# A change to a kernel

A Trainium2 kernel in raw Bass. Each change is traced through the code before it is run; then its result is given, and at the end why.

## The inputs

From the reference program:

~~~python
D_MODEL = 2048
BATCH = 1
SEQ = 256
DEPTH = 2
EXPAND = 2
D_INNER = EXPAND * D_MODEL
CONV_K = 4
EPS = 1e-6
LRU_WIDTH = D_INNER // 2
LRU_BLOCKS = 16
LRU_BLOCK = LRU_WIDTH // LRU_BLOCKS
LRU_C = 8.0
MLSTM_WIDTH = D_INNER - LRU_WIDTH
MLSTM_HEADS = 4
MLSTM_DV = MLSTM_WIDTH // MLSTM_HEADS
MLSTM_DQK = MLSTM_DV // 2
MLSTM_CHUNK = 64
MLSTM_GATE_IN = MLSTM_HEADS * (2 * MLSTM_DQK + MLSTM_DV)
EVEN_IN = LRU_WIDTH + MLSTM_WIDTH + D_INNER
SSD_HEADDIM = 64
SSD_HEADS = D_INNER // SSD_HEADDIM
SSD_GROUPS = 8
SSD_HPG = SSD_HEADS // SSD_GROUPS
SSD_STATE = 128
SSD_CHUNK = 128
SSD_CONV_DIM = D_INNER + 2 * SSD_GROUPS * SSD_STATE
SSD_IN = D_INNER + SSD_CONV_DIM + SSD_HEADS
N_EVEN = (DEPTH + 1) // 2
N_ODD = DEPTH // 2
DEPTH_2 = 1
D_SSM = 1024
SSM_GROUP = 16
N_SSM_GROUPS = D_SSM // SSM_GROUP
SSM_STATE = 64
SSM_DT_MIN = 1e-3
SSM_DT_MAX = 1e-1
GLA_HEADS = 4
GLA_DK = 128
GLA_DV = 256
GLA_GATE_RANK = 16
GLA_GATE_NORM = 16.0
GLA_CHUNK = 32
DIFF_HEADS = 4
def setup_inputs(seed=0):
    out = dict(first_inputs(seed))
    for name, value in second_inputs(seed + 1).items():
        if name != "x":
            out[name + "_2"] = value
    return out
def setup_inputs(seed=0):
    import zlib
    import numpy as np
    out = dict(_drawn_inputs(seed))
    spreads = {}
    factors = {'e_lru_ba': 8.0, 'e_lru_bx': 6.327, 'diff_lam_q1_2': 3.238}
    for name, (base, spread) in spreads.items():
        noise = np.random.default_rng([zlib.crc32(name.encode()), seed]).standard_normal(out[name].shape)
        drawn = base * np.exp(spread * noise) if base else spread * noise
        out[name] = __import__('jax').numpy.asarray(drawn.astype(out[name].dtype))
    for name, factor in factors.items():
        out[name] = (out[name] * factor).astype(out[name].dtype)
    return out
~~~

## The kernel

This version passes the check below. Parts that the changes do not touch are left out, as marked.

~~~python
from collections import namedtuple
from contextlib import ExitStack
import numpy as np
from concourse import mybir
F32 = mybir.dt.float32
F32R = mybir.dt.float32r
ACT = mybir.ActivationFunctionType
ALU = mybir.AluOpType
AX = mybir.AxisListType.X
MUL, ADD, SUB, MAX, MIN = ALU.mult, ALU.add, ALU.subtract, ALU.max, ALU.min
UB = 8
# ... lines 12 to 17 stand in the diff
    ("lru_lam", 16), ("conv_m_w", 64), ("conv_m_b", 16), ("b_if", 1), ("m_norm", 16),
    ("o_norm", 16), ("o_conv_w", 192), ("o_conv_b", 48), ("dt_bias", 1), ("a_log", 1),
    ("d_skip", 32), ("gnorm", 32), ("final_norm", 16), ("norm_mix", 16), ("a_re", 32),
    ("a_im", 32), ("log_dt", 32), ("ssm_d", 8), ("gla_b", 4), ("gla_norm", 2),
# ... lines 22 to 30 left out
SHP = [("ident", 128), ("ones", 128), ("mask", 384), ("gmask", 128), ("creset", 256), ("cmask", 8)]
# ... lines 32 to 37 left out
Tile = namedtuple("Tile", "kind args w c width x form")
Part = namedtuple("Part", "tile ks first last")
Go = namedtuple("Go", "chain args")
End = namedtuple("End", "chain args")
# ... lines 42 to 48 stand in the diff
}
def tile(kind, args, w, c, x="xn", width=128, form="f"):
    return Tile(kind, args, w, c, width, x, form)
def whole(t, kt):
    return Part(t, list(range(kt)), True, True)
def plan():
# ... lines 55 to 57 left out
    for k in range(16):
        if k < 15:
            p.append(Now("norm0", (k + 1,)))
        if k == 15:
            p.append(Now("consts", ()))
            p.append(Now("nend", (0,)))
# ... lines 64 to 107 left out
            p.append(whole(tile("xv", (g, s), "o_w_in", cols_[s]), 16))
# ... lines 109 to 115 left out
            p.append(whole(tile("zs", (g, j), "o_w_in", 512 * g + 128 * j), 16))
# ... lines 117 to 159 left out
        p.append(whole(tile("db", (n,), "diff_w_br_2", 128 * n, "dos"), 8))
# ... lines 161 to 237 left out
class Lane:
    def __init__(self, e, sem, marks):
        self.e, self.sem, self.n, self.marks, self.met = e, sem, 0, marks, {}
    def one(self, *names):
        self.n += 1
        for name in names:
            self.marks[name] = (self.sem, self.n)
        return self.sem, 1
    def note(self, name):
        self.marks[name] = (self.sem, self.n)
    @property
    def last(self):
        return self.sem, self.n
    def wait_ge(self, sem, n):
        if self.met.get(sem.name, 0) < n:
            self.met[sem.name] = n
            self.e.wait_ge(sem, n)
class Dry:
    def _none(self, *args, **kwargs):
# ... lines 257 to 259 left out
class Map:
    def __init__(self, nc, base, end):
        self.nc, self.at, self.end = nc, base, end
    def __call__(self, name, cols, dt=F32, rows=128):
        t = self.nc.alloc_sbuf_tensor_at(name, [rows, cols], dt, offset=self.at)
        self.at += (cols * 4 + 31) // 32 * 32
        assert self.at <= self.end, (name, self.at, self.end)
        return t[:, :]
def v3(ap, a):
# ... lines 269 to 275 stand in the diff
        end = nc.sbuf_usable_end
        fx = Map(nc, base, end)
        RAW = v3(fx("RAW", NRAW * UB * 128), NRAW)
        WH = v3(fx("WH", NW * UB * 128, F32R), NW)
        WL = v3(fx("WL", NW * UB * 128, F32R), NW)
        XN = v3(fx("XN", 16 * 512, F32R), 16)
        CV = fx("CV", NVEC)
        CS = fx("CS", NSHP)
        RSB = fx("RSB", 256)
        SQF = fx("SQ", 1024)
# ... lines 286 to 293 stand in the diff
        YS1 = v3(m("YS1", 32 * 512, F32R), 32)
        OZ = v3(m("OZ", 16 * 256), 16)
        w1 = m.at
# ... lines 297 to 310 left out
        ROWS = [m(f"ROW{i}", 256, rows=4) for i in range(6)]
        ONER = m("ONER", 256, rows=4)
        top_at = (end - 2304) // 32 * 32
        m = Map(nc, top_at, end)
        RC = m("RC", 512, rows=4)
# ... lines 316 to 318 left out
        ZBb = [v3(m(f"ZB{i}", 512), 2) for i in range(2)]
# ... lines 320 to 333 left out
        SPT = [m(f"SPt{i}", 16) for i in range(3)]
        m = Map(nc, XT, end)
        TMP = v3(m("TMP", 512), 2)
# ... lines 337 to 353 stand in the diff
        XP = v3(m("XP", 6 * 259), 6)
        RT = [XV1[0:64, i, :] for i in range(4)]
        ONE64 = XV1[0:64, 4, :]
# ... lines 357 to 366 left out
        DBI = m("DBI", 1024)
# ... lines 368 to 387 left out
        GQ = [m(f"GQ{i}", 256) for i in range(2)]
        GK = [m(f"GK{i}", 256) for i in range(2)]
# ... lines 390 to 397 left out
        ALR = m("ALR", 256, rows=16)
        WG = m("WG", 512, rows=16)
# ... lines 400 to 415 left out
        PS = [ctx.enter_context(nc.psum_tensor(f"ps{i}", [128, 512], F32))[:, :] for i in range(8)]
        def sem(name):
            return ctx.enter_context(nc.semaphore(name))
# ... lines 419 to 425 stand in the diff
        marks = {n: (s, 16) for n, s in dma_in.items()}
        where = {}
        counted = []
        def at(*name):
            return marks[name if name in marks else name[0]] if counted else (sp_none, 0)
        def bank(*user):
            return PS[where[user]] if counted else PS[0]
        def cv(name, c, n=1, rows=slice(0, 128)):
            return CV[rows, VOFF[name] + c:VOFF[name] + c + n]
        def cs(name, n=None, c=0, rows=slice(0, 128)):
            w = dict(SHP)[name]
            return CS[rows, SOFF[name] + c:SOFF[name] + c + (n or w)]
        ident, ones = cs("ident"), cs("ones")
        LAYER = {"e_w_in": 0, "o_w_in": 1, "w_in_2": 2, "ffn_w_up_2": 3}
        def tensor(e):
            pe = Lane(e, pe_done, marks)
            rings = {"main": [0, 1, 2, 3], "side": [4, 5, 6, 7], "y": []}
            turn = {"main": 0, "side": 0, "y": 0}
# ... lines 444 to 446 left out
            def take(ring, *user):
                ids = rings[ring]
                while ids[turn[ring] % len(ids)] in kept:
                    turn[ring] += 1
                b = ids[turn[ring] % len(ids)]
                turn[ring] += 1
                if b in holder:
                    pe.wait_ge(*at("free", *holder[b]))
                holder[b] = user
                where[user] = b
                return PS[b]
            def mm(dst, l, r, start=True, stop=True):
                return pe.e.matmul(dst, l, r, start=start, stop=stop, skip_group_check=True)
            def moving(t, k):
# ... lines 461 to 463 left out
                if t.x == "xc":
                    pe.wait_ge(*at("xc", t.args[0]))
                    return XCS[t.args[0] % 2][:, k, :]
                if t.x == "xm":
                    pe.wait_ge(*at("xmr", t.args[0]))
                    return XMS[t.args[0] % 2][:, k, :]
                if t.x == "lru":
                    pe.wait_ge(*at("xll", t.args[0]))
# ... lines 472 to 493 left out
            def block(t, k, start, stop):
                id_ = (t.kind,) + t.args
                if start:
                    open_[id_] = [take("main", *id_)]
                    if t.form == "t":
                        open_[id_].append(take("main", *id_, "b"))
# ... lines 500 to 514 left out
                        mm(banks[s], xh, h, start, False)
                        mm(banks[s], xh, l, False, False)
                        i = mm(banks[s], xl, h, False, stop)
                    blk[0] += 4
# ... lines 519 to 526 stand in the diff
                if L == 2:
                    pe.wait_ge(*at("sq1", L, 15))
                    mm(take("side", "nsum1", L)[:, 0:256], ones, RS1).then_inc(*pe.one(("nsum1", L)))
            def gate(kt, src):
                if gates_n[0] == 0:
                    take("side", "gates")
                    kept.add(holder_of("gates"))
                    pe.wait_ge(*at("wif"))
                i = mm(PS[holder_of("gates")][0:36, 0:256], WIF[:, kt, :], src, gates_n[0] == 0, gates_n[0] == 31)
# ... lines 536 to 543 left out
            def k_(h, j, s):
# ... lines 545 to 547 left out
            def v(h, j, s):
# ... lines 549 to 552 left out
                if gates_n[0] == 32:
                    i.then_inc(*pe.one(("gates",)))
                b = take("side", "vt", h, j)
                pe.e.transpose(b[:, 0:128], VF[:, j, 0:128], ident)
                pe.e.transpose(b[:, 128:256], VF[:, j, 128:256], ident).then_inc(*pe.one(("vt", h, j)))
            def gates(s):
                if s == 1:
                    kept.discard(holder_of("gates"))
                if s == 3:
# ... lines 562 to 564 left out
                    mm(b[:, 4:8], ROWS[2][:, 128:256], ident[0:4, 0:4]).then_inc(*pe.one(("gt",)))
            def heads(s):
                h, s = divmod(s, 12)
                Q, K, VT = QKV[h]
                if s == 0:
                    b0 = take("side", "at0", h)
                    pe.wait_ge(*at("rc"))
                    mm(b0, ident[0:4, h:h + 1].to_broadcast([4, 128]), RC).then_inc(*pe.one(("at0", h)))
                    b1 = take("side", "at1", h)
# ... lines 574 to 577 left out
                    mm(b1[:, 256:384], K[:, 1, 128:256], Q[:, 1, 128:256], False, True).then_inc(*pe.one(("at1", h)))
                if s == 4:
# ... lines 580 to 583 left out
                    for n in range(2):
                        bn = take("side", "atn", h, n)
# ... lines 586 to 590 left out
                if s == 7:
                    b = take("side", "ats", h)
                    pe.wait_ge(*at("hsq", h))
                    mm(b[:, 0:256], ones, SQ[:, 0, 0:256]).then_inc(*pe.one(("ats", h)))
            def dts(s):
                if s == 4:
                    b = take("side", "dtt")
                    pe.wait_ge(*at("csx"))
                    idn = ident[0:64, 0:64]
                    pe.e.transpose(b[:, 0:64], CSX[:, 0:128], idn)
                    pe.e.transpose(b[:, 64:128], CSX[:, 128:256], idn)
                    pe.e.transpose(b[:, 128:192], DTR[:, 0:128], idn)
                    pe.e.transpose(b[:, 192:256], DTR[:, 128:256], idn).then_inc(*pe.one(("dtt",)))
            def ssd(g, s):
                B_, C_, XS_ = XV[g % 2][:, 0, :], XV[g % 2][:, 1, :], XV[g % 2][:, 2:6, :]
                if s == 0:
                    b = take("side", "cb", g)
                    pe.wait_ge(*at("xvs", g))
                    mm(b[:, 0:256], B_[:, 0:128], C_)
                    mm(b[:, 256:384], B_[:, 128:256], C_[:, 128:256]).then_inc(*pe.one(("cb", g)))
                    for t in range(2):
                        b = take("side", "xt", g, t)
# ... lines 613 to 628 stand in the diff
                    b = PS[holder_of("yb", g, e_ // 4)]
                    c, r, d = 256 * ((e_ % 4) // 2), 64 * (e_ % 2), DB[e_ % 3]
                    pe.wait_ge(*at("msk", g, e_))
# ... lines 632 to 641 stand in the diff
            def rst():
                b = take("side", "rst")
                pe.wait_ge(*at("rs", 2))
                mm(b[:, 0:1], RSB[0:1, 0:128], ones[0:1, 0:1])
                mm(b[:, 1:2], RSB[0:1, 128:256], ones[0:1, 0:1]).then_inc(*pe.one(("rst0",)))
            def ring3():
                rings.update(main=[0, 1, 2], side=[3, 4, 5, 6], y=[7])
            def ring4():
                rings.update(main=[0, 1, 2, 3], side=[4, 5, 6, 7], y=[])
            def s5(s):
                for n, r in s5_tiles(s):
                    ft, q_ = n // 4, n % 4
                    rows = slice(32 * q_, 32 * q_ + 32)
                    if r == 0:
                        b = take("side", "bu", n)
                        pe.wait_ge(*at("us", ft))
                        pe.wait_ge(*at("b1"))
                        pe.wait_ge(*at("b2"))
                        mm(b[:, 0:256], BR[rows, ft, :], US[rows, ft, :])
                        mm(b[:, 256:512], BI[rows, ft, :], US[rows, ft, :]).then_inc(*pe.one(("bu", n)))
                    if r == 6:
                        if q_ == 0:
                            take("y", "sy", ft)
# ... lines 665 to 667 left out
                        mm(b[rows, 0:256], CR[:, n, :], HH[:, 0, :], True, False)
                        mm(b[rows, 0:256], CI[:, n, :], HH[:, 1, :], False, True).then_inc(*pe.one(("sy", n)))
            def dec(h, s):
                if s == 3:
                    b = take("side", "dec", h)
                    pe.wait_ge(*at("wg"))
# ... lines 674 to 717 left out
            def diff(h, s):
                Q, VT = DQ[h % 2], DVT[h // 2]
                if s == 0:
                    for j in range(2):
                        b = take("side", "ds", h, j)
# ... lines 723 to 725 left out
                if s == 3:
                    b = take("side", "dw", h)
                    pe.wait_ge(*at("dsw", h))
                    pe.e.transpose(b[:, 0:128], DS[0][:, 256:384], ident)
                    pe.e.transpose(b[:, 128:256], DS[0][:, 0:128], ident)
                    pe.e.transpose(b[:, 256:384], DS[0][:, 128:256], ident).then_inc(*pe.one(("dw", h)))
                if s == 4:
                    b = take("side", "do", h)
# ... lines 734 to 743 left out
                if s == 6:
                    b = take("side", "dnm", h)
                    pe.wait_ge(*at("dsq", h))
                    mm(b[:, 0:256], ones, SQ[:, 0, 0:256]).then_inc(*pe.one(("dnm", h)))
            def last():
                pe.wait_ge(*at("sq", 4, 15))
                mm(take("side", "nsum", 4)[:, 0:256], ones, RSB).then_inc(*pe.one(("nsum", 4)))
# ... lines 751 to 757 stand in the diff
            act = Lane(e, act_done, marks)
            def fn(dst, src, f, *names, bias=0.0, scale=1.0, accum=None):
                act.wait_ge(*act.last)
                if accum is None:
                    act.e.activation(dst, src, f, bias=bias, scale=scale).then_inc(*act.one(*names))
                else:
                    act.e.activation(dst, src, f, bias=bias, scale=scale, accum_out=accum).then_inc(*act.one(*names))
            def unit(u):
                for w in range(u + NW - 1 if u else 0, min(u + NW, NUNITS)):
# ... lines 767 to 769 left out
                    act.e.activation(WH[:, w % NW, :], RAW[:, w % NRAW, :], ACT.Copy).then_inc(*act.one(("wh", w)))
# ... lines 771 to 777 left out
            def norm_tile(L, k, x, tmp):
# ... lines 779 to 782 left out
                fn(XN[:, k, 0:256], tmp[:, k % 2, :], ACT.Copy, ("xh", L, k))
# ... lines 784 to 786 left out
            def rsqrt(dst, src, n, *names):
                fn(dst, src, ACT.Ln, bias=EPSC, scale=1.0 / n)
                fn(dst, dst, ACT.Exp, *names, scale=-0.5)
            def nend(L):
# ... lines 791 to 805 left out
            def k_(h, j, s):
                if s == 0:
                    act.wait_ge(*at("tile", "k", h, j))
                    fn(QKV[h][1][:, j, :], bank("k", h, j)[:, 0:256], ACT.Copy, ("kd", h, j), ("free", "k", h, j),
                       scale=0.0625)
# ... lines 811 to 818 left out
            def gates(s):
                GI, FX, L1, L2, L3, GC = ROWS
                if s == 0:
                    act.wait_ge(*at("gates"))
                    fn(GI, bank("gates")[0:4, 0:256], ACT.Identity, bias=cv("b_if", 0, rows=slice(0, 4)))
                    fn(FX, bank("gates")[32:36, 0:256], ACT.Identity, ("gfx",), ("free", "gates"),
                       bias=cv("b_if", 0, rows=slice(32, 36)))
# ... lines 826 to 861 left out
            def ix(j, s):
                act.wait_ge(*at("tile", "ix", j))
                fn(IB[:, j % 2, :], bank("ix", j)[:, 0:256], ACT.Sigmoid, ("ixd", j), ("free", "ix", j),
                   bias=cv("lru_bx", j))
            def tail(p, s):
# ... lines 867 to 883 left out
            def heads(s):
# ... lines 885 to 890 left out
                if s == 2:
                    act.wait_ge(*at("ebm", h))
                    fn(EB[:, 0:256], EB[:, 0:256], ACT.Exp, bias=AT[:, h:h + 1])
                    fn(EB[:, 256:384], EB[:, 256:384], ACT.Exp, ("ebe", h), bias=AT[:, 4 + h:5 + h])
# ... lines 895 to 901 left out
                if s == 9:
                    act.wait_ge(*at("hn", h))
                    fn(YS1[:, 16 + 4 * h:20 + 4 * h, 0:256], HB, ACT.Copy, ("yhh", h))
            def eo(n, s):
                norm_tile(1, n, X, TMP)
            def dts(s):
                if s == 0:
                    act.wait_ge(*at("dtb"))
                    fn(RT[1], RT[0], ACT.Abs)
                    fn(RT[1], RT[1], ACT.Exp, ("dt1",), scale=-1.0)
                    fn(EA, cv("a_log", 0, rows=slice(0, 64)), ACT.Exp, ("ea",))
                if s == 1:
                    act.wait_ge(*at("dt2"))
                    fn(DTR, RT[2], ACT.Ln, ("dt3",))
            def xv(g, s_, s):
                if s_ == 5:
                    act.wait_ge(*at("xvc", g))
                    fn(XV[g % 2], XV[g % 2], ACT.Silu, ("xvs", g))
            def zs(g, j, s):
                if j == 3:
# ... lines 922 to 951 stand in the diff
                norm_tile(2, n, X, TMP)
            def s5c(s):
                lr, dt, mag, th, r, s1, c1, den, fr_, fi_ = P1
                if s == 0:
                    act.wait_ge(*at("tile", "u", 0))
                    fn(dt, cv("log_dt", 0, 32), ACT.Exp, ("sdt",))
                if s == 1:
                    act.wait_ge(*at("smag"))
                    fn(mag, mag, ACT.Exp, ("smg",))
                if s == 2:
                    act.wait_ge(*at("sth"))
                    fn(s1, th, ACT.Sin)
                    fn(c1, th, ACT.Sin, ("ssin",), scale=0.5)
            def gv(n, s):
                act.wait_ge(*at("tile", "gv", n))
                act.wait_ge(*at("rst"))
                fn(GVT[n][:, 0, :], bank("gv", n), ACT.Copy, ("free", "gv", n), scale=RST[:, 0:1])
                fn(GVT[n][:, 1, :], bank("gv", n, "b"), ACT.Copy, ("gvt", n), ("free", "gv", n, "b"), scale=RST[:, 1:2])
            def dv(n, s):
                act.wait_ge(*at("tile", "dv", n))
                fn(DVT[n][:, 0, :], bank("dv", n), ACT.Copy, ("free", "dv", n), scale=RST[:, 0:1])
                fn(DVT[n][:, 1, :], bank("dv", n, "b"), ACT.Copy, ("dvt", n), ("free", "dv", n, "b"), scale=RST[:, 1:2])
            def dec(h, s):
                GE1, DL = GE1s[h % 2], DLs[h % 2]
                if s == 4:
# ... lines 977 to 981 left out
                    fn(GE1, bank("dec", h)[:, 0:256], ACT.Identity, ("free", "dec", h), bias=cv("gla_b", h))
# ... lines 983 to 992 left out
            def gla(h, s):
# ... lines 994 to 996 left out
                if s == 2:
# ... lines 998 to 1001 left out
                    for c in range(7):
                        fn(KTM[:, c, :], b[:, 128 * (c // 4):128 * (c // 4) + 128], ACT.Copy, ("ktm", h),
                           scale=cs("cmask", 1, c % 4))
# ... lines 1005 to 1082 left out
            def last():
# ... lines 1084 to 1086 left out
            act.wait_ge(*at("cv"))
            act.wait_ge(*at("cs"))
# ... lines 1089 to 1094 left out
        def vector(e):
            dve = Lane(e, dve_done, marks)
            def tt(dst, a, b, op, *names):
                dve.wait_ge(*dve.last)
                dve.e.tensor_tensor(dst, a, b, op).then_inc(*dve.one(*names))
            def ts(dst, a, s1, s2, o0, o1, *names):
                dve.wait_ge(*dve.last)
                if s2 is None:
                    dve.e.tensor_scalar(dst, a, s1, None, o0).then_inc(*dve.one(*names))
                else:
                    dve.e.tensor_scalar(dst, a, s1, s2, o0, o1).then_inc(*dve.one(*names))
            def stt(dst, a, s, b, o0, o1, *names):
                dve.wait_ge(*dve.last)
                dve.e.scalar_tensor_tensor(out=dst, in0=a, scalar=s, in1=b, op0=o0, op1=o1).then_inc(*dve.one(*names))
            def copy(dst, src, *names):
                dve.wait_ge(*dve.last)
                dve.e.tensor_copy(dst, src).then_inc(*dve.one(*names))
            def fill(dst, x, *names):
                dve.wait_ge(*dve.last)
                dve.e.memset(dst, x).then_inc(*dve.one(*names))
            def recip(dst, src, *names):
                dve.wait_ge(*dve.last)
                dve.e.reciprocal(dst, src).then_inc(*dve.one(*names))
            def scan(dst, a, b, init, o0, o1, *names):
                dve.wait_ge(*dve.last)
                dve.e.tensor_tensor_scan(dst, a, b, init, o0, o1).then_inc(*dve.one(*names))
            def rmax(dst, src, *names):
                dve.wait_ge(*dve.last)
# ... lines 1123 to 1133 left out
            def evac(dst, L, *id_, more=(), rows=slice(0, 128)):
                dve.wait_ge(*at("tile", *id_))
                dve.wait_ge(*at("rs", L))
                tt(dst, bank(*id_)[rows, 0:256], RSB[rows, :], MUL, ("free",) + id_, *more)
            def conv(dst, src, w, b, taps, *names):
                ts(dst, src[:, taps - 1:taps + 255], w(taps - 1), b, MUL, ADD)
                for t in range(taps - 2, -1, -1):
                    stt(dst, src[:, t:t + 256], w(t), dst, MUL, ADD, *(names if t == 0 else ()))
# ... lines 1142 to 1144 left out
            def norm_tile(L, k, x, tmp, w):
                t = tmp[:, k % 2, :]
                if L == 2:
                    ts(t, x[:, k, :], cv("final_norm", k), None, MUL, None, ("xf", L, k))
                    dve.wait_ge(*at("sq1r", L, k))
                    ts(t, t, cv(w, k), None, MUL, None, ("xw", L, k))
                else:
                    ts(t, x[:, k, :], cv(w, k), None, MUL, None, ("xw", L, k))
# ... lines 1153 to 1159 left out
            def softplus_mid(t1, t2):
                ts(t2, t1, 1.0, None, ADD, None)
            def softplus_end(dst, x, t1, t2, *names):
                ts(t2, t2, -1.0, 1e-30, ADD, ADD)
                recip(t2, t2)
                stt(dst, dst, 1e-30, t2, ADD, MUL)
# ... lines 1166 to 1173 stand in the diff
                    if h == 0:
                        for i in range(2):
                            if j == 0:
# ... lines 1177 to 1182 left out
                    conv(XMC[:, j, :], XMP[p][:, j, :], lambda t: cv("conv_m_w", 16 * t + c), cv("conv_m_b", c), 4,
# ... lines 1184 to 1189 left out
            def q(h, j, s):
                if s == 0:
                    dve.wait_ge(*at("tile", "q", h, j))
                    copy(QKV[h][0][:, j, :], bank("q", h, j)[:, 0:256], ("qd", h, j), ("free", "q", h, j))
            def v(h, j, s):
                if s == 0:
# ... lines 1196 to 1198 left out
                    copy(VF[:, j, :], bank("v", h, j)[:, 0:256], ("vf", h, j), ("free", "v", h, j))
            def gates(s):
# ... lines 1201 to 1222 left out
            def z(j, s):
                if s == 0:
                    evac(ZQ[:, j % 4, :], 0, "z", j, more=[("zq", j)])
                if s == 1 and j % 4 == 3:
                    dve.wait_ge(*at("zs", j // 4))
# ... lines 1228 to 1255 left out
            def tail(p, s):
# ... lines 1257 to 1274 left out
            def heads(s):
# ... lines 1276 to 1287 left out
                if s == 5:
# ... lines 1289 to 1295 left out
                    for n in range(2):
                        dve.wait_ge(*at("atn", h, n))
                        tt(HB[:, 2 * n:2 * n + 2, :], v3(bank("atn", h, n), 2), DN.unsqueeze(1).to_broadcast([128, 2, 256]),
                           MUL, ("hb", h), ("free", "atn", h, n))
                if s == 9:
                    dve.wait_ge(*at("rsh", h))
                    for j in range(4):
                        stt(HB[:, j, :], HB[:, j, :], cv("m_norm", 4 * h + j), RS2, MUL, MUL)
# ... lines 1304 to 1307 left out
            def project(L, kind, n, load, w):
                dve.wait_ge(*at("tile", kind, n))
                dve.wait_ge(*at(load))
                tt(X[:, n, :], X[:, n, :], bank(kind, n)[:, 0:256], ADD, ("free", kind, n))
                norm_tile(L, n, X, TMP, w)
            def eo(n, s):
                project(1, "eo", n, "x1", "o_norm")
            def dt(s):
                dve.wait_ge(*at("st1"))
                evac(RT[0], 1, "dt", rows=slice(0, 64))
            def dts(s):
                if s == 0:
                    ts(RT[0], RT[0], cv("dt_bias", 0, rows=slice(0, 64)), None, ADD, None, ("dtb",))
                    fill(ONE64, 1.0)
                    fill(XP[:, :, 0:3], 0.0)
                if s == 1:
                    softplus_wait = at("ea")
                    dve.wait_ge(*softplus_wait)
                    ts(RT[2], RT[1], 1.0, None, ADD, None, ("dt2",))
                if s == 2:
                    dve.wait_ge(*at("dt3"))
# ... lines 1329 to 1336 stand in the diff
                    ts(NCST, b[:, 0:128], -1.0, None, MUL, None)
                    copy(DTT, b[:, 128:256], ("dts",), ("free", "dtt"))
            def xv(g, s_, s):
                c = [32 + g, 40 + g, 4 * g, 4 * g + 1, 4 * g + 2, 4 * g + 3][s_]
                evac(XP[:, s_, 3:259], 1, "xv", g, s_)
# ... lines 1342 to 1347 stand in the diff
                if s == 0:
                    if g:
                        dve.wait_ge(*at("ymm", g - 1, 7))
                    dve.wait_ge(*at("dts"))
                    for t in range(2):
                        dve.wait_ge(*at("xt", g, t))
# ... lines 1354 to 1365 stand in the diff
                    for n in range(2):
                        b = bank("yb", g, n)
                        for j in range(2):
                            q_ = 2 * n + j
                            stt(YB[:, q_, :], XS_[:, q_, :], cv("d_skip", 4 * g + q_), b[:, 256 * j:256 * j + 256],
# ... lines 1371 to 1381 stand in the diff
                project(2, "oo", n, "x2", "norm_mix")
            def nend2():
                dve.wait_ge(*at("rsa", 2))
                dve.wait_ge(*at("nsum1", 2))
                copy(RS1, RSB)
# ... lines 1387 to 1390 left out
            def rst():
                dve.wait_ge(*at("rst0"))
                copy(RST, bank("rst")[:, 0:2], ("rst",), ("free", "rst"))
            def nx(s):
                for k in range(4 * s, 4 * s + 4):
                    stt(X[:, k, :], X[:, k, :], cv("final_norm", k), RS1, MUL, MUL, ("nx", s))
            def s5c(s):
                lr, dt, mag, th, r, s1, c1, den, fr_, fi_ = P1
                li = cv("a_im", 0, 32)
                if s == 0:
                    ts(lr, cv("a_re", 0, 32), -1e-4, None, MIN, None)
# ... lines 1402 to 1404 left out
                    ts(r, th, 1.0 / TWO_PI, 12582912.0, MUL, ADD)
                    ts(r, r, -12582912.0, None, ADD, None)
                if s == 1:
                    ts(c1, r, -6.28125, None, MUL, None)
                    tt(th, th, c1, ADD)
                    stt(th, r, -0.0019350051879882812, th, MUL, ADD)
                    stt(th, r, -3.0199160505063e-07, th, MUL, ADD)
                    ts(th, th, 3.1415925, -3.1415925, MIN, MAX, ("sth",))
# ... lines 1413 to 1442 left out
                if s == 6:
                    dve.wait_ge(*at("c1"))
                    dve.wait_ge(*at("c2"))
# ... lines 1446 to 1452 left out
            def u(j, s):
                if j == 2:
                    dve.wait_ge(*at("st2"))
# ... lines 1456 to 1473 left out
            def gla(h, s):
                q_, k_, GE1, DL = GQ[h % 2], GK[h % 2], GE1s[h % 2], DLs[h % 2]
# ... lines 1476 to 1527 left out
            def diff(h, s):
                if s == 1:
                    bias = DBI[:, 256 * h:256 * h + 256]
                    dve.wait_ge(*at("db"))
# ... lines 1532 to 1548 left out
            def s5(s):
                for n, r in s5_tiles(s):
# ... lines 1551 to 1553 left out
                    c2 = cc.unsqueeze(1).to_broadcast([128, 2, 256])
# ... lines 1555 to 1589 left out
            def db(n, s):
                if n == 0:
                    dve.wait_ge(*at("do", 1))
                dve.wait_ge(*at("tile", "db", n))
# ... lines 1594 to 1635 left out
            def last():
# ... lines 1637 to 1640 left out
            dve.wait_ge(*at("cv"))
            dve.wait_ge(*at("cs"))
            walk(lambda t, k, a, b: None, unit, {
                "norm0": norm0, "consts": consts, "xm": xm, "q": q, "v": v, "gates": gates, "z": z, "lru0": lru0,
                "lruc": lruc, "xl": xl, "zl": zl, "tail": tail, "heads": heads, "eo": eo, "dt": dt, "dts": dts, "xv": xv,
                "zs": zs, "ssd": ssd, "oo": oo, "nend2": nend2, "rst": rst, "nx": nx, "s5c": s5c, "u": u, "al": al,
                "gq": gq, "gk": gk, "gr": gr, "dec": dec, "gla": gla, "lam": lam, "dq": dq, "diff": diff, "s5": s5,
                "g12": g12, "gb": gb, "db": db, "g0": g0, "gg": gg, "gl": gl, "wo": wo, "ffn0": ffn0, "up": up, "dn": dn,
                "last": last})
        def gpsimd(e):
            pool = Lane(e, pool_done, marks)
            def tt(dst, a, b, op, *names):
                pool.wait_ge(*pool.last)
                pool.e.tensor_tensor(dst, a, b, op).then_inc(*pool.one(*names))
            def fill(dst, x, *names):
                pool.wait_ge(*pool.last)
# ... lines 1657 to 1670 left out
            def heads(s):
                h, s = divmod(s, 12)
                if s == 5:
# ... lines 1674 to 1680 stand in the diff
                if s == 9:
                    pool.wait_ge(*at("gsqr", h))
                    tt(SQ[:, 0, 0:256], SQ[:, 0, 0:256], SQ[:, 0, 256:512], ADD, ("gsq", h))
# ... lines 1684 to 1687 left out
            def phases(b, r):
# ... lines 1689 to 1700 left out
                Cq = PW[:, 0, l, a].unsqueeze(2).to_broadcast([128, 2, q])
                Sq = PW[:, 1, l, a].unsqueeze(2).to_broadcast([128, 2, q])
# ... lines 1703 to 1710 left out
            def s5(s):
                for n, r in s5_tiles(s):
# ... lines 1713 to 1715 left out
                    if r == 2:
                        pool.wait_ge(*at("bx", n))
                        tt(BS, BS, ss.unsqueeze(1).to_broadcast([128, 2, 256]), MUL, ("bsm", n))
# ... lines 1719 to 1725 left out
            walk(lambda t, k, a, b: None, lambda u: None, {
                "norm0": lambda k: squares(0, k), "eo": lambda n, s: squares(1, n), "oo": lambda n, s: squares(2, n),
                "wo": lambda n, s: squares(3, n), "dn": lambda n, s: squares(4, n), "heads": heads, "ssd": ssd,
                "gla": gla, "diff": diff, "s5": s5})
        def sync(e):
            sp = Lane(e, sp_none, marks)
            def load(dst, src, name):
                sp.e.dma_start(dst, src).then_inc(dma_in[name], 16)
            def raw(w):
                if w < NUNITS:
                    sp.e.dma_start(RAW[:, w % NRAW, :], args["w"][w]).then_inc(raw_in[w % NRAW], 16)
            def unit(u):
                for w in range(u + NW - 2 if u else 0, min(u + NW - 1, NUNITS)):
                    sp.wait_ge(*at("wl", w))
                    raw(w + NRAW)
            def x0(q):
                load(X0[:, 4 * q:4 * q + 4, :], args["x"][:, 4 * q:4 * q + 4, :], f"x0{q}")
            def x1():
                sp.wait_ge(*at("ysh", 3))
                load(X, args["x"], "x1")
# ... lines 1746 to 1751 stand in the diff
                sp.wait_ge(*at("xvc", 7))
                load(X, scratch, "x2")
            def s5l():
                sp.wait_ge(*at("rs", 2))
                load(BR, args["b_re"], "b1")
                load(BI, args["b_im"], "b2")
                load(CRR, args["c_re"], "c1")
                load(CIR, args["c_im"], "c2")
            def st2():
                sp.wait_ge(*at("nx", 3))
                load(scratch, X, "st2")
            def wg():
                sp.wait_ge(*at("cc"))
                load(WG, args["w_gate"], "wg")
            def dbl():
                sp.wait_ge(*at("go", 3))
                load(DBI, args["dbias"], "db")
            def x3():
                sp.wait_ge(*at("zsd"))
                sp.wait_ge(*at("st2"))
                load(X, scratch, "x3")
            def last():
                for i in range(4):
                    sp.wait_ge(*at("fin", i))
                    sp.e.dma_start(out[:, 4 * i:4 * i + 4, :], X[:, 4 * i:4 * i + 4, :]).then_inc(out_done, 16)
                sp.wait_ge(out_done, 64)
            load(CV, args["vec"], "cv")
            x0(0)
            load(CS, args["shp"], "cs")
            load(WIF, args["w_if"], "wif")
            raw(0)
            x0(1)
            x0(2)
            raw(1)
            x0(3)
# ... lines 1787 to 1793 stand in the diff
        block = ctx.enter_context(nc.Block())
        block.tensor(tensor)
        block.scalar(scalar)
# ... lines 1797 to 1857 left out
def host_arrays(I, order):
    I = {k: np.asarray(v) for k, v in I.items()}
    x = np.ascontiguousarray(I["x"][0].T.reshape(16, 128, 256).transpose(1, 0, 2))
    wif = I["e_w_if"][0].reshape(32, 128, 8).transpose(1, 0, 2)
    w_if = np.zeros((128, 32, 36), np.float32)
    w_if[:, :, 0:4] = wif[:, :, 0:4]
    w_if[:, :, 32:36] = wif[:, :, 4:8]
# ... lines 1865 to 1879 left out
           "w_if": (128, 32, 36), "w_gate": (16, 512), "w": (NUNITS, 128, UB * 128),
           "b_re": (128, 8, 128), "b_im": (128, 8, 128), "c_re": (128, 32, 32), "c_im": (128, 32, 32)}
def program(nc):
# ... lines 1883 to 1889 stand in the diff
    nc = _bacc.Bacc("TRN2", target_bir_lowering=False, num_devices=1)
    program(nc)
    arrays = {f"in_{n}": np.ascontiguousarray(a) for n, a in host_arrays(inputs, ORDER).items()}
# ... lines 1893 to 1895 left out
~~~

## The check

Each version is built for the chip and then run in the instruction-level simulator with its race detector on. The run must end, and the outputs must be finite and agree with the reference within bounds. A version can fail by a data race, a semaphore race, a deadlock, NaN or inf, wrong values, a read of memory that it has not written, or a refusal by the build. The simulator fills memory that was never written with NaN and refuses most reads of bytes that still belong to an earlier tile.

## Change 1, to the kernel above

~~~diff
--- before.py
+++ after.py
@@ -12,6 +12,7 @@
 NRAW = 4
 NW = 4
 NEG = -1.0e30
+NCSB = 5
 TWO_PI = 6.283185307179586
 VEC = [
     ("e_norm", 16), ("conv_l_w", 64), ("conv_l_b", 16), ("lru_ba", 16), ("lru_bx", 16),
@@ -42,7 +43,7 @@
 Now = namedtuple("Now", "step args")
 STEPS = {
     "xm": 2, "q": 2, "k": 2, "v": 2, "o": 1, "gates": 5, "z": 2, "lruc": 3, "xl": 2, "zl": 1, "ra": 1, "ix": 1,
-    "tail": 6, "heads": 48, "eo": 1, "dt": 1, "dts": 6, "xv": 1, "zs": 1, "ssd": 17, "oo": 1, "nx": 4,
+    "tail": 6, "heads": 48, "eo": 1, "dt": 1, "dts": 6, "xv": 1, "zs": 1, "ssd": 16, "oo": 1, "nx": 4,
     "s5c": 7, "u": 1, "al": 1, "gv": 1, "gq": 1, "gk": 1, "gr": 1, "dec": 7, "gla": 14, "lam": 3,
     "dv": 1, "dq": 1, "diff": 10, "g12": 1, "gb": 1, "db": 1, "g0": 1, "gg": 1, "gl": 2, "s5": 181, "wo": 1,
     "up": 3, "dn": 1,
@@ -269,7 +270,7 @@
     return ap.rearrange("p (a b) -> p a b", a=a)
 def flat(ap):
     return ap.rearrange("p a b -> p (a b)")
-def build(nc, args, out, scratch):
+def build(nc, args, out, scratch, sums):
     ctx = ExitStack()
     with ctx:
         base = (nc.sbuf_base + 31) // 32 * 32
@@ -286,8 +287,7 @@
         SQ, SQ4 = v3(SQF, 2), v3(SQF, 4)
         RS1 = fx("RS1", 256)
         RST = fx("RST", 2)
-        identr = fx("identr", 128, F32R)
-        maskr = fx("maskr", 384, F32R)
+        TRI = fx("TRI", 384)
         EPSC = fx("epsc", 1)
         R0 = fx.at
         m = Map(nc, R0, end)
@@ -337,17 +337,17 @@
         X = v3(m("X", 16 * 256), 16)
         m = Map(nc, R0, end)
         YS2 = v3(m("YS2", 32 * 512, F32R), 32)
-        CSX = m("CSX", 384, rows=64)
-        DTR = m("DTR", 256, rows=64)
         NCST = m("NCST", 128)
         DTT = m("DTT", 128)
         ZB = v3(m("ZB2", 4 * 256), 4)
+        CSX, DTR = ZB[0:64, 0, :], ZB[0:64, 1, :]
         XDT = v3(m("XDT", 1024), 2)
         CBm = m("CBm", 384)
         DB = [m(f"DB{i}", 384) for i in range(3)]
         YB = v3(m("YB", 1024), 4)
         RS3 = m("RS3", 256)
         XV1 = v3(m("XV1", 6 * 256), 6)
+        CSB = [m(f"CSB{i}", 256) for i in range(NCSB)]
         assert m.at <= XT + 2048
         m = Map(nc, XT + 2048, end)
         XV = [v3(m("XV0", 6 * 256), 6), XV1]
@@ -419,7 +419,8 @@
         pe_done, dve_done, act_done, pool_done = [sem(n) for n in ("pe_done", "dve_done", "act_done", "pool_done")]
         sp_none = sem("sp_none")
         raw_in = [sem(f"raw_in{i}") for i in range(NRAW)]
-        loads = ["cv", "cs", "wif", "x1", "st1", "x2", "st2", "b1", "b2", "c1", "c2", "wg", "db", "x3"]
+        csb_in = [sem(f"csb_in{i}") for i in range(NCSB)]
+        loads = ["cst", "cv", "cs", "wif", "x1", "st1", "x2", "st2", "b1", "b2", "c1", "c2", "wg", "db", "x3"]
         loads += [f"x0{q}" for q in range(4)]
         dma_in = {n: sem(f"in_{n}") for n in loads}
         out_done = sem("out_done")
@@ -519,8 +520,6 @@
                 names = ([("used", u)] if blk[0] % UB == 0 else []) + ([("tile",) + id_] if stop else [])
                 if names:
                     i.then_inc(*pe.one(*names))
-            def consts():
-                pe.wait_ge(*at("maskr"))
             def nend(L):
                 pe.wait_ge(*at("sq", L, 15))
                 mm(take("side", "nsum", L)[:, 0:256], ones, RSB).then_inc(*pe.one(("nsum", L)))
@@ -613,16 +612,8 @@
                         for j in range(4):
                             i = pe.e.transpose(b[:, 128 * j:128 * j + 128], XS_[:, j, 128 * t:128 * t + 128], ident)
                         i.then_inc(*pe.one(("xt", g, t)))
-                if 1 <= s <= 8:
-                    e_ = s - 1
-                    h = 8 * g + e_
-                    b = take("side", "bc", g, e_)
-                    pe.wait_ge(*at("dts"))
-                    mm(b[:, 0:384], identr, maskr, True, False)
-                    mm(b[:, 0:384], ident[0:64, h:h + 1].to_broadcast([64, 128]), CSX, False, True).then_inc(
-                        *pe.one(("bc", g, e_)))
-                if 4 <= s <= 11:
-                    e_ = s - 4
+                if 3 <= s <= 10:
+                    e_ = s - 3
                     if e_ % 4 == 0:
                         take("side", "yb", g, e_ // 4)
                         kept.add(holder_of("yb", g, e_ // 4))
@@ -632,10 +623,10 @@
                     mm(b[r:r + 64, c:c + 256], XDT[:, 0, 64 * e_:64 * e_ + 64], d[:, 0:256], True, False)
                     mm(b[r:r + 64, c + 128:c + 256], XDT[:, 1, 64 * e_:64 * e_ + 64], d[:, 256:384], False,
                        True).then_inc(*pe.one(("ymm", g, e_)))
-                if s == 12:
+                if s == 11:
                     kept.discard(holder_of("yb", g, 0))
                     kept.discard(holder_of("yb", g, 1))
-                if s == 14:
+                if s == 13:
                     b = take("side", "y2s", g)
                     pe.wait_ge(*at("ysq", g))
                     mm(b[:, 0:256], ones, SQ[:, 0, 0:256]).then_inc(*pe.one(("y2s", g)))
@@ -751,7 +742,7 @@
             pe.wait_ge(*at("cv"))
             pe.wait_ge(*at("cs"))
             walk(block, lambda u: None, {
-                "consts": consts, "nend": nend, "q": q, "k": k_, "v": v, "gates": gates, "heads": heads, "dts": dts,
+                "nend": nend, "q": q, "k": k_, "v": v, "gates": gates, "heads": heads, "dts": dts,
                 "ssd": ssd, "rst": rst, "ring3": ring3, "ring4": ring4, "s5": s5, "dec": dec, "gla": gla, "lam": lam,
                 "diff": diff, "last": last})
         def scalar(e):
@@ -922,30 +913,25 @@
                     act.wait_ge(*at("zsr", g))
                     fn(ZB, ZB, ACT.Silu, ("zsd_", g))
             def ssd(g, s):
-                if s == 0:
-                    act.wait_ge(*at("cb", g))
-                    if g:
-                        act.wait_ge(*at("msk", g - 1, 7))
-                    fn(CBm, bank("cb", g)[:, 0:384], ACT.Copy, ("cbm", g), ("free", "cb", g))
-                if 2 <= s <= 9:
-                    e_ = s - 2
-                    h, d, b = 8 * g + e_, DB[e_ % 3], bank("bc", g, e_)
-                    act.wait_ge(*at("bc", g, e_))
+                if 1 <= s <= 8:
+                    e_ = s - 1
+                    h, d = 8 * g + e_, DB[e_ % 3]
+                    b = CSB[h % NCSB]
+                    act.wait_ge(csb_in[h % NCSB], 16 * (h // NCSB + 1))
                     if 8 * g + e_ > 2:
                         p = 8 * g + e_
                         back = [x for x in range(p - 8, p) if x >= 0 and (x % 8) % 3 == e_ % 3][-1]
                         act.wait_ge(*at("ymm", back // 8, back % 8))
-                    fn(d[:, 0:256], b[:, 0:256], ACT.Exp, bias=NCST[:, h:h + 1])
-                    fn(d[:, 256:384], b[:, 256:384], ACT.Exp, ("dec_", g, e_), ("free", "bc", g, e_),
-                       bias=NCST[:, 64 + h:65 + h])
-                if s == 13:
+                    fn(d[:, 0:256], b, ACT.Exp, bias=NCST[:, h:h + 1])
+                    fn(d[:, 256:384], b[:, 128:256], ACT.Exp, ("dec_", g, e_), bias=NCST[:, 64 + h:65 + h])
+                if s == 12:
                     act.wait_ge(*at("yz", g))
                     for w in range(2):
                         fn(SQ[:, w, :], flat(YB[:, 2 * w:2 * w + 2, :]), ACT.Square, ("ysqr", g))
-                if s == 14:
+                if s == 13:
                     act.wait_ge(*at("y2s", g))
                     rsqrt(RS3, bank("y2s", g)[:, 0:256], 512, ("rsy", g), ("free", "y2s", g))
-                if s == 15:
+                if s == 14:
                     act.wait_ge(*at("yn", g))
                     fn(YS2[:, 4 * g:4 * g + 4, 0:256], YB, ACT.Copy, ("y2h", g))
             def oo(n, s):
@@ -1166,8 +1152,7 @@
                 tt(dst, dst, t1, MUL)
                 stt(dst, x, 0.0, dst, MAX, ADD, *names)
             def consts():
-                copy(identr, ident)
-                copy(maskr, cs("mask"), ("maskr",))
+                ts(TRI, cs("mask"), 0.0, None, ALU.is_ge, None)
             def xm(h, j, s):
                 p, c = h % 2, 4 * h + j
                 if s == 0:
@@ -1329,8 +1314,7 @@
                     softplus_end(DTR, RT[0], RT[1], RT[2])
                 if s == 3:
                     ts(RT[3], DTR, EA, -1.0, MUL, MUL)
-                    scan(CSX[:, 0:256], ONE64, RT[3], 0.0, MUL, ADD)
-                    copy(CSX[:, 256:384], CSX[:, 128:256], ("csx",))
+                    scan(CSX, ONE64, RT[3], 0.0, MUL, ADD, ("csx",))
                 if s == 5:
                     dve.wait_ge(*at("dtt"))
                     b = bank("dtt")
@@ -1342,6 +1326,8 @@
                 conv(XV[g % 2][:, s_, :], XP[:, s_, :], lambda t: cv("o_conv_w", 48 * t + c), cv("o_conv_b", c), 4,
                      ("xvc", g))
             def zs(g, j, s):
+                if g == 0 and j == 0:
+                    dve.wait_ge(*at("cst"))
                 evac(ZB[:, j, :], 1, "zs", g, j, more=[("zsr", g)])
             def ssd(g, s):
                 XS_ = XV[g % 2][:, 2:6, :]
@@ -1354,12 +1340,13 @@
                         d = DTT[:, 64 * t + 8 * g:64 * t + 8 * g + 8].unsqueeze(2).to_broadcast([128, 8, 64])
                         tt(XDT[:, t, :].rearrange("p (h d) -> p h d", h=8),
                            bank("xt", g, t).rearrange("p (h d) -> p h d", h=8), d, MUL, ("free", "xt", g, t))
-                if 3 <= s <= 10:
-                    e_ = s - 3
+                    dve.wait_ge(*at("cb", g))
+                    tt(CBm, bank("cb", g)[:, 0:384], TRI, MUL, ("free", "cb", g))
+                if 2 <= s <= 9:
+                    e_ = s - 2
                     dve.wait_ge(*at("dec_", g, e_))
-                    dve.wait_ge(*at("cbm", g))
-                    tt(DB[e_ % 3], DB[e_ % 3], CBm, MUL, ("msk", g, e_))
-                if s == 12:
+                    stt(DB[e_ % 3], DB[e_ % 3], 1.0, CBm, MIN, MUL, ("msk", g, e_))
+                if s == 11:
                     if g:
                         dve.wait_ge(*at("y2h", g - 1))
                     dve.wait_ge(*at("ymm", g, 7))
@@ -1371,11 +1358,11 @@
                                 MUL, ADD, ("free", "yb", g, n))
                     dve.wait_ge(*at("zsd_", g))
                     tt(YB, YB, ZB, MUL, ("yz", g))
-                if s == 15:
+                if s == 14:
                     dve.wait_ge(*at("rsy", g))
                     for j in range(4):
                         stt(YB[:, j, :], YB[:, j, :], cv("gnorm", 4 * g + j), RS3, MUL, MUL, ("yn", g))
-                if s == 16:
+                if s == 15:
                     dve.wait_ge(*at("y2h", g))
                     rest(YS2[:, 4 * g:4 * g + 4, :], YB, ("y2", g))
             def oo(n, s):
@@ -1674,7 +1661,7 @@
                     pool.wait_ge(*at("hsqr", h))
                     halves(("hsq", h))
             def ssd(g, s):
-                if s == 13:
+                if s == 12:
                     pool.wait_ge(*at("ysqr", g))
                     halves(("ysq", g))
             def gla(h, s):
@@ -1746,6 +1733,23 @@
             def st1():
                 sp.wait_ge(*at("xw", 1, 15))
                 load(scratch, X, "st1")
+            def csb(h):
+                if h < 64:
+                    sp.e.dma_start(CSB[h % NCSB], sums[h:h + 1, :].to_broadcast([128, 256])).then_inc(csb_in[h % NCSB], 16)
+            def dts(s):
+                if s == 4:
+                    sp.wait_ge(*at("csx"))
+                    load(sums, CSX, "cst")
+                if s == 5:
+                    sp.wait_ge(*at("cst"))
+                    sp.wait_ge(*at("st1"))
+                    for h in range(NCSB):
+                        csb(h)
+            def ssd(g, s):
+                if 1 <= s <= 8:
+                    e_ = s - 1
+                    sp.wait_ge(*at("dec_", g, e_))
+                    csb(8 * g + e_ + NCSB)
             def x2():
                 sp.wait_ge(*at("st1"))
                 sp.wait_ge(*at("free", "yb", 6, 1))
@@ -1787,7 +1791,7 @@
             raw(2)
             raw(3)
             walk(lambda t, k, a, b: None, unit, {
-                "x1": x1, "st1": st1, "x2": x2, "s5l": s5l, "st2": st2, "wg": wg, "dbl": dbl, "x3": x3, "last": last})
+                "x1": x1, "st1": st1, "dts": dts, "ssd": ssd, "x2": x2, "s5l": s5l, "st2": st2, "wg": wg, "dbl": dbl, "x3": x3, "last": last})
         for engine in (tensor, scalar, vector, gpsimd, sync):
             engine(Dry())
         counted.append(True)
@@ -1883,7 +1887,8 @@
     args = {n: nc.dram_tensor(f"in_{n}", s, F32, kind="ExternalInput").ap() for n, s in _SHAPES.items()}
     out = nc.dram_tensor("out_0", (128, 16, 256), F32, kind="ExternalOutput").ap()
     scratch = nc.dram_tensor("scratch_0", (128, 16, 256), F32).ap()
-    build(nc, args, out, scratch)
+    sums = nc.dram_tensor("sums_0", (64, 256), F32).ap()
+    build(nc, args, out, scratch, sums)
 def kernel(**inputs):
     import concourse.bacc as _bacc
     from concourse.bass_utils import run_bass_kernel_spmd as _run
~~~

### Trace

1. Hunks in order.
- `NCSB = 5`; `"ssd"` goes from 17 to 16 steps; `build` and `program` gain DRAM `sums` (64, 256).
- `identr` and `maskr` give way to `TRI` (384 columns), written in DVE `consts`.
- `CSX`, `DTR` become views `ZB[0:64, 0, :]`, `ZB[0:64, 1, :]`; five new buffers `CSB0..4` of 256 columns.
- New semaphores `csb_in0..4` and `in_cst`.
- PE: `consts` and the `bc` matmuls removed; later steps shift down by one.
- ACT `ssd`: the `CBm` copy removed; Exp reads `CSB` from SBUF.
- DVE: `CSX` scan is 256 wide; `zs(0,0)` waits `cst`; `CBm = bank * TRI`; `stt` with `MIN`, `MUL`.
- Pool step 13 becomes 12. SP gains `csb`, `dts`, `ssd`.

2. Space. Fixed region: 128+384 columns out, 384 in, so `R0` drops 512 bytes. The layer-1 map loses 384+256 columns (2560 bytes) and gains 5×1024 = 5120, net +2560, with its end moving +2048. The test is `assert m.at <= XT + 2048`; the definition of `XT` is left out, so the total cannot be formed.

3. Values of the Exp. Before, the bank held mask + cumulative sum: `mm(b[:, 0:384], identr, maskr, True, False)` and then row h of `CSX` broadcast to all partitions. The name `NEG = -1.0e30` and the new `is_ge 0.0` test show the mask as 0 or very negative, so the exponent was pushed down for masked entries before Exp. The `bc` block took that protection with it.
Now: `fn(d[:, 0:256], b, ACT.Exp, bias=NCST[:, h:h + 1])`. `b[p, t] = CSX[h, t]`, and `NCST[p, h] = -CSX[h, p]` from the transpose and `ts(NCST, b[:, 0:128], -1.0, ...)`. `RT[3] = DTR * EA * -1.0` is at most 0, since `DTR` is a softplus and `EA` an exponential, so `CSX` falls along t. The exponent is `CSX[h,t] - CSX[h,p]`: at most 0 for t ≥ p, positive for t < p, namely the sum of dt·A over up to 127 tokens. The second call has the same form for tokens 128..255.

4. Does that overflow? fp32 overflows above an exponent of about 88.7, which takes a mean dt·A above 0.70 over 127 tokens, in any one of 64 heads and either half. The draws of `a_log` and `dt_bias` are left out. The structure says `DTR` is a softplus of bias plus a projection over 2048 normalised inputs, and the rate `exp(a_log)` differs per head. A head with rate 8 needs a mean dt of only 0.09; rate 16 needs 0.044. With 64 heads, one head crossing is likely. The author's `MIN` with 1.0 is itself a clamp for large values. `stt(DB, DB, 1.0, CBm, MIN, MUL)` turns inf into 1.0 and `CBm` is 0 there through `TRI`, so the final arithmetic is finite. But `DB` holds inf between the ACT write and the DVE read, and the failure class covers inf on the way. The Trainium skill, "ScalarE: Activation LUTs", says exp overflows far on the positive side. Finding: probable inf in `DB`, dependent on input size.

5. Kept entries. For t ≥ p the value is at most 1, so `MIN` leaves it alone. `b[:, 128:256]` equals the removed copy `CSX[:, 256:384]`. `CBm` is finite times 0 or 1. Values match the earlier version wherever the mask was 0.

6. `csb_in` counts. Slot h % 5 receives loads h = r, r+5, …; ACT waits `16 * (h // 5 + 1)`. h=0: slot 0, 16. h=5: slot 0, 32, issued after `dec_(0,0)`. h=37: slot 2, 128, issued after `dec_` of h=32. h=63: slot 3, 208, issued after h=58; h+5 ≥ 64 issues nothing. Each load waits on the second Exp reading that slot, and the second `fn` waited `act.last` for the first. One DMA is in flight per semaphore, as the Trainium skill, "DMA: Bandwidth & Descriptors", asks; it also allows a repeating source. The slot overwrite is ordered.

7. `sums`. Written by `load(sums, CSX, "cst")` after `csx`; first read after `sp.wait_ge(*at("cst"))`. Closed by that wait. The first `CSB` writes land on bytes shared with earlier maps; SP waits `st1`, which follows `xw(1,15)`, the last `eo` tile, the same guard DVE uses in `dt`.

8. `NCST` read by ACT. The old chain was PE `dts` wait then `bc`. The new chain from DVE: `csx`, `cst`, `csb_in`, which covers only the scan at step 3, while `NCST` is written at step 5. Is there another ACT wait on DVE after step 5? `xv` has `act.wait_ge(*at("xvc", g))` and `zs` has `zsr`. `xvc(0)` is a DVE count reached after the sixth `xv` tile of group 0. `ssd(0)` needs `xvs(0)` on PE, so it follows in the plan. Whether `dts` step 5 precedes the last `xv` or `zs` tile of group 0 depends on plan lines left out. Step 0 of `dts` fills `XP`, and six steps against six `xv` tiles plus four `zs` tiles makes coverage plausible; also `RT` aliases `XV1`, used from g=1. This remains an open, possible race.

9. `ZB` aliasing. `zs(0,0)` writes `ZB[:, 0, :]` over `CSX`. The DMA read is ordered by the new `cst` wait. PE's transposes of `CSX` and `DTR` end at `dtt`, which DVE waits for in `dts` step 5. If `zs(0,0)` came before that step in DVE order, the PE read could be unguarded; if it came before step 3, `cst` would deadlock. The order is in omitted plan lines. The author guarded only `cst`, consistent with `dts` ending first.

10. `CBm`. Now written and read only on DVE, each op waiting `dve.last`. `cb` is waited and its bank freed by DVE. PE at step 0 takes `cb`, `xt0`, `xt1`, three of four side banks, issuing `cb` first, so DVE waiting `xt` before `cb` makes no cycle. `TRI` is written on DVE long before.

11. Step shifts. ACT e at s=e+1, DVE at e+2, PE at e+3; `DB` reuse still waits `ymm` of `back`. For e=3, s=4, it needs `ymm(g,0)` from s=3. SP's `dec_` wait at step s is met by ACT at the same step, and ACT's `csb_in` was issued five heads earlier. SP blocking delays `raw` loads only until ACT reaches that step; ACT's `unit` needs raws issued earlier in the common walk. Steps 11, 12, 13, 14, 15 agree across PE, ACT, DVE and Pool, and 15 is the last of 16.

12. Weighing. A space refusal would come first but cannot be shown. The races of steps 8 and 9 rest on unseen order and look covered. The removal of the mask ahead of Exp is printed and holds on every schedule; with likely decay sizes `DB` receives inf at `fn(d[:, 0:256], b, ACT.Exp, ...)`. The forecast is an inf on the way, with a pass as the alternative should the exponents stay below 88 or the clamped inf be tolerated.

Verdict before the run: it produces NaN or inf (chance of passing: 30 in 100).

### Result

The version produced NaN or inf.

~~~text
NonfiniteError: dt.float32@CSB0_128_set:[[256, 128], [1, 256]]_acted has 788 nonfinite elements, 2.40478515625%
~~~

## Trying a fix

Step 4 found it: the Exp reading `CSB0`, 128 by 256, returns the 788 nonfinite values (2.40478515625% of 32768). `MIN` with 1.0 follows too late. The exponent needs its cap at 0 before Exp; DVE, owner of `NCST`, also closes step 8's doubt.

~~~diff
--- before.py
+++ after.py
@@ -916,13 +916,7 @@
                 if 1 <= s <= 8:
                     e_ = s - 1
-                    h, d = 8 * g + e_, DB[e_ % 3]
-                    b = CSB[h % NCSB]
-                    act.wait_ge(csb_in[h % NCSB], 16 * (h // NCSB + 1))
-                    if 8 * g + e_ > 2:
-                        p = 8 * g + e_
-                        back = [x for x in range(p - 8, p) if x >= 0 and (x % 8) % 3 == e_ % 3][-1]
-                        act.wait_ge(*at("ymm", back // 8, back % 8))
-                    fn(d[:, 0:256], b, ACT.Exp, bias=NCST[:, h:h + 1])
-                    fn(d[:, 256:384], b[:, 128:256], ACT.Exp, ("dec_", g, e_), bias=NCST[:, 64 + h:65 + h])
+                    d = DB[e_ % 3]
+                    act.wait_ge(*at("expo", g, e_))
+                    fn(d, d, ACT.Exp, ("dec_", g, e_))
                 if s == 12:
                     act.wait_ge(*at("yz", g))
@@ -1343,4 +1337,14 @@
                     dve.wait_ge(*at("cb", g))
                     tt(CBm, bank("cb", g)[:, 0:384], TRI, MUL, ("free", "cb", g))
+                if 1 <= s <= 8:
+                    e_ = s - 1
+                    h, d = 8 * g + e_, DB[e_ % 3]
+                    b = CSB[h % NCSB]
+                    dve.wait_ge(csb_in[h % NCSB], 16 * (h // NCSB + 1))
+                    if h > 2:
+                        back = [x for x in range(h - 8, h) if x >= 0 and (x % 8) % 3 == e_ % 3][-1]
+                        dve.wait_ge(*at("ymm", back // 8, back % 8))
+                    ts(d[:, 0:256], b, NCST[:, h:h + 1], 0.0, ADD, MIN)
+                    ts(d[:, 256:384], b[:, 128:256], NCST[:, 64 + h:65 + h], 0.0, ADD, MIN, ("expo", g, e_))
                 if 2 <= s <= 9:
                     e_ = s - 2
~~~

Exp now sees at most 0, while kept entries are unchanged. DVE takes over the `csb_in` and `ymm` waits; SP's refill after `dec_` still follows the reads through `expo`. The new risk is a deadlock from DVE waiting on PE: each wait points to an earlier step, and no buffer is added. A race in the unseen plan order, hidden by the stop, remains possible. A pass is likely. Chance of passing: 77 in 100.

The patched version passed the check.

The run confirms that the capped exponents stay finite and that the moved waits hold in the simulator; the patched version was not run on a chip. It cures the fault. It gives up ScalarE's fused bias for two more DVE instructions a head and a DVE-to-ScalarE wait. SP still waits for `dec_`, though `expo` already ends the reads of `CSB`. Step 8's doubt was not tested alone.

## Why change 1 failed

The deciding rule is the simulator's, as its message shows: an activation's own result must be finite, even where a later instruction would discard the inf. In the passing kernel `mm(b[:, 0:384], identr, maskr, True, False)` put the mask into the bank before the Exp read it; the change moved the masking behind it.

By the code, `MIN` with 1.0 and the zero in `CBm` would likely discard the overflow on a chip (not run). The fault shown is thus the nonfinite result of the `Exp`, which the simulator refuses; wrong outputs were not shown.

The trace in hindsight. Steps 3 and 4 decided it and hold: the exponent is positive for t < p, and the inf stands in `DB` before the clamp. The `csb_in` waits of step 6 recount to 16, 32, 128 and 208.

Step 3 inferred the mask's values, and step 4 guessed the decay sizes, because the lines that set them are left out; the first run settles that exponents overflow and that a clamped inf is refused.

Steps 2, 8 and 9 rested on left-out lines. The patched version keeps the space and the `ZB` aliasing, so the doubts of steps 2 and 9 close for the build and simulator only. Step 8's is not settled for the failing version: the patch moves the printed reads of `NCST` to DVE, which also writes it.

To carry over. When a change moves a mask from before an `Exp` to after it, work out the sign and range of the exponent on the masked entries. A clamp placed after the activation does not keep the activation's own output finite.
